# A change to a kernel

A Trainium2 kernel in raw Bass. Each change is traced through the code before it is run; then its result is given, and at the end why.

## The inputs

From the reference program:

~~~python
D_MODEL = 1024
BATCH = 1
SEQ = 1024
DEPTH = 1
HEAD_DIM = 64
BLOCK = 128
NEG_INF = -1e30
A_HEADS = 8
A_KV_HEADS = 2
A_WINDOW = 128
B_HEADS = 8
B_PATTERNS = ((128, 1), (512, 4), (2048, 16))
C_HEADS = 8
IDX_HEADS = 4
IDX_DIM = 64
TOPK_MAX = 256
D_HEADS = 8
N_BRANCH = 4
BRANCH_WIDTH = 8 * HEAD_DIM
N_ALIBI_HEADS = A_HEADS + B_HEADS + C_HEADS
D_FF = 2816
CONV_WIDTH = 3
LN_EPS = 1e-5
DEEPNORM_ALPHA = (2 * DEPTH) ** 0.25
DEEPNORM_BETA = (8 * DEPTH) ** -0.25
IN_SPLIT_SIZES = (
    A_HEADS * HEAD_DIM, A_KV_HEADS * HEAD_DIM, A_KV_HEADS * HEAD_DIM,
    B_HEADS * HEAD_DIM, B_HEADS * HEAD_DIM, B_HEADS * HEAD_DIM,
    C_HEADS * HEAD_DIM, HEAD_DIM, HEAD_DIM, IDX_HEADS * IDX_DIM, IDX_DIM, IDX_HEADS,
    D_HEADS * HEAD_DIM, D_HEADS * HEAD_DIM, D_HEADS * HEAD_DIM, D_HEADS,
)
IN_WIDTH = sum(IN_SPLIT_SIZES)
kernel_name = "hybrid_gated_parallel_mixer_deepnorm"
_drawn_inputs = setup_inputs
def setup_inputs(seed: int = 0) -> dict:
    key = jax.random.key(seed)
    ks = jax.random.split(key, 17)
    nrm = lambda k, shape, scale: jax.random.normal(k, shape, jnp.float32) * scale
    return {
        "x": nrm(ks[0], (BATCH, SEQ, D_MODEL), 1.0),
        "w_in": nrm(ks[1], (DEPTH, D_MODEL, IN_WIDTH), D_MODEL ** -0.5),
        "b_forget": jnp.linspace(1.0, 6.0, D_HEADS, dtype=jnp.float32)[None] + nrm(ks[2], (DEPTH, D_HEADS), 0.1),
        "sinks": nrm(ks[3], (DEPTH, A_HEADS), 0.5),
        "w_branch": nrm(ks[4], (DEPTH, N_BRANCH, BRANCH_WIDTH, D_MODEL), BRANCH_WIDTH ** -0.5),
        "w_gate": nrm(ks[5], (DEPTH, D_MODEL, N_BRANCH * D_MODEL), D_MODEL ** -0.5),
        "b_gate": nrm(ks[6], (DEPTH, N_BRANCH * D_MODEL), 0.1),
        "w_out": nrm(ks[7], (DEPTH, D_MODEL, D_MODEL), DEEPNORM_BETA * D_MODEL ** -0.5),
        "ln1_g": 1.0 + nrm(ks[8], (DEPTH, D_MODEL), 0.02),
        "ln1_b": nrm(ks[9], (DEPTH, D_MODEL), 0.02),
        "w_up": nrm(ks[10], (DEPTH, D_MODEL, D_FF), D_MODEL ** -0.5),
        "w_ffn_gate": nrm(ks[11], (DEPTH, D_MODEL, D_FF), D_MODEL ** -0.5),
        "conv_w": nrm(ks[12], (DEPTH, CONV_WIDTH, D_FF), CONV_WIDTH ** -0.5),
        "conv_b": nrm(ks[13], (DEPTH, D_FF), 0.02),
        "w_down": nrm(ks[14], (DEPTH, D_FF, D_MODEL), DEEPNORM_BETA * D_FF ** -0.5),
        "ln2_g": 1.0 + nrm(ks[15], (DEPTH, D_MODEL), 0.02),
        "ln2_b": nrm(ks[16], (DEPTH, D_MODEL), 0.02),
    }
def setup_inputs(seed=0):
    import zlib
    import numpy as np
    out = dict(_drawn_inputs(seed))
    spreads = {}
    factors = {'sinks': 6.62,
     'b_gate': 7.101,
     'ln1_g': 2.854,
     'ln1_b': 2.708,
     'conv_b': 8.0,
     'ln2_g': 2.863,
     'ln2_b': 2.858}
    for name, (base, spread) in spreads.items():
        noise = np.random.default_rng([zlib.crc32(name.encode()), seed]).standard_normal(out[name].shape)
        drawn = base * np.exp(spread * noise) if base else spread * noise
        out[name] = jnp.asarray(drawn.astype(out[name].dtype))
    for name, factor in factors.items():
        out[name] = (out[name] * factor).astype(out[name].dtype)
    return out
~~~

## The kernel

This version passes the check below. Parts that the changes do not touch are left out, as marked.

~~~python
import math
from contextlib import ExitStack
import numpy as np
import concourse.bass as bass
from concourse import mybir
F32 = mybir.dt.float32
F32R = mybir.dt.float32r
BF16 = mybir.dt.bfloat16
U32 = mybir.dt.uint32
U8 = mybir.dt.uint8
ALU = mybir.AluOpType
ACT = mybir.ActivationFunctionType
P = 128
D_MODEL = 1024
SEQ = 1024
NTOK = SEQ // P
NKT = D_MODEL // P
HALF = 512
HD = 64
HEADS = 8
BRANCH_WIDTH = HEADS * HD
IDX_HEADS = 4
TOPK = 256
D_FF = 2816
NFF = D_FF // P
NCONV = 3
H_SLOTS = 8
# ... lines 28 to 30 left out
A, B, C, D = range(4)
# ... lines 32 to 38 left out
SLOPES = {A: SLOPE[0::3], B: SLOPE[1::3], C: SLOPE[2::3]}
SCALE = HD ** -0.5
IW_ROW = HD + HEADS
DIST0 = SEQ - P
FIRST_TOPK = TOPK // P
# ... lines 44 to 49 left out
PT_SLOTS = 3
# ... lines 51 to 61 left out
    def next(self, k=1):
        self.n += k
        return self.n
# ... lines 65 to 87 left out
BANK_OF = [sorted(set(_banks), key=_banks.index).index(g) for g in _banks]
# ... lines 89 to 91 left out
    return br in (B, D) or (br, pr) == (A, 0)
# ... lines 93 to 109 left out
    elif br in (B, D):
# ... lines 111 to 127 left out
    if br in (B, D):
        return g == 1 or (pr < PAIRS - 1 and g in (7, 18))
    return g == 3 and (br, pr) != (C, 0)
def topk_at(br, g):
    return {B: (4, 5, 7, 8, 9, 12, 16, 18, 20), A: (1, 3, 8)}.get(br, ()).count(g)
def steps():
    out = [("x",), ("ik_f_iw",), ("iq", 0), ("iq", 1), ("iw",), ("scores",)]
    for nb, br in enumerate(BRANCH_ORDER):
        if br == C:
# ... lines 137 to 144 stand in the diff
        out += [("v_c",)] if br == C else [("v", br, 0)]
        out += [("attn", br, pr) for pr in range(PAIRS)]
        out += [("osplit", br), ("merge", br, nb == 0)]
    out += [("outproj",), ("up",), ("down",)]
# ... lines 149 to 155 left out
def build_layer(nc, x, w_in, b_forget, sinks, w_branch, w_gate, b_gate, w_out, ln1_g, ln1_b,
# ... lines 157 to 159 left out
    def sem(name):
        return ctx.enter_context(nc.semaphore(name))
    def sb(name, shape, dt=F32, scope=ctx):
        return scope.enter_context(nc.sbuf_tensor(name, shape, dt))
    with ctx:
        act_hi = sb("act_hi", [P, NKT, SEQ], F32R)
        act_lo = sb("act_lo", [P, NKT, SEQ], F32R)
# ... lines 167 to 171 left out
        gate_bias = sb("gate_bias", [P, 4 * NKT])
        convw = sb("convw", [P, NCONV, NFF])
        convb = sb("convb", [P, NFF])
# ... lines 175 to 177 left out
        heads = sb("heads", [P, 8, SEQ], F32R, mixer)
        o_t = sb("o_t", [P, 4, SEQ], F32, mixer)
        score = sb("score", [P, SC_COLS], F32, mixer)
        prob = sb("prob", [P, 3, SEQ], F32, mixer)
        pt_hi = sb("pt_hi", [P, PT_SLOTS, HALF], F32R, mixer)
        pt_lo = sb("pt_lo", [P, PT_SLOTS, HALF], F32R, mixer)
# ... lines 184 to 186 left out
        o_top = sb("o_top", [P, HALF], F32, mixer)
        ident_b = sb("ident_b", [P, P], BF16, mixer)
        causal_b = sb("causal_b", [P, P], BF16, mixer)
        causal_neg = sb("causal_neg", [P, P], F32, mixer)
        iw_t = sb("iw_t", [P, NTOK, IDX_HEADS], F32, mixer)
        forget = sb("forget", [P, 1], F32, mixer)
# ... lines 193 to 198 stand in the diff
        gelu_s = sb("gelu_s", [P, SEQ], F32, ffn)
        ffn.close()
        projection = ExitStack()
        wo_late = sb("wo_late", [P, 2, 4, D_MODEL], F32R, projection)
        wo_early = sb("wo_early", [P, 2, 4, D_MODEL], F32R, projection)
# ... lines 204 to 206 left out
        pair = [ctx.enter_context(nc.psum_tensor(f"pair{k}", [P, 1024], F32)) for k in range(2)]
        chunk2 = ctx.enter_context(nc.psum_tensor("chunk2", [P, 1024], F32))
        obank2 = ctx.enter_context(nc.psum_tensor("obank2", [P, 1024], F32))
        chunk = [chunk2[:, 0:HALF], chunk2[:, HALF:1024]]
        obank = [obank2[:, 0:HALF], obank2[:, HALF:1024]]
        c_dram = nc.dram_tensor("c_forget", [HEADS, SEQ], F32, kind="Internal").ap()
        x_loaded = [sem(f"x_loaded{t}") for t in range(NTOK)]
        params_loaded = sem("params_loaded")
        late_params = sem("late_params")
        ident_ready = sem("ident_ready")
        consts_ready = sem("consts_ready")
        raw_loaded = [sem(f"raw_loaded{k}") for k in range(2)]
        hi_ready = sem("hi_ready")
        lo_ready = sem("lo_ready")
        down_used = sem("down_used")
        pair_full = [sem(f"pair_full{k}") for k in range(2)]
        pair_free = [sem(f"pair_free{k}") for k in range(2)]
        q_placed = sem("q_placed")
# ... lines 225 to 230 stand in the diff
        obank_free = sem("obank_free")
        act_part = sem("act_part")
        vec_step = sem("vec_step")
        act_step = sem("act_step")
        pool_step = sem("pool_step")
        exp_done = sem("exp_done")
        rsum_ready = sem("rsum_ready")
        prob_ready = sem("prob_ready")
        pv_used = sem("pv_used")
        vec_part = sem("vec_part")
        c_ready = sem("c_ready")
        c_stored = sem("c_stored")
        c_bias = [sem(f"c_bias{k}") for k in range(2)]
        bias_used = sem("bias_used")
        split_done = sem("split_done")
        ln_loaded = sem("ln_loaded")
        out_ready = sem("out_ready")
        scaled = sem("scaled")
        out_shifted = sem("out_shifted")
        out_stored = sem("out_stored")
        block = ctx.enter_context(nc.Block())
        junk = {where: free.bitcast(U8).rearrange("p (s x) -> p s x", s=2) for where, free in
                (("merge", o_top[:, :]), (B, mid[:, 6, 0:HALF]), (A, prob[:, 0, HALF:SEQ]))}
        v_view = heads[:, 6:8, :].rearrange("p s x -> p (s x)").rearrange(
            "p (t h c) -> p t h c", h=2, c=P)
# ... lines 256 to 261 stand in the diff
        ring_list = []
        split_order = []
        tile_released = []
        def ln_stat(t):
# ... lines 266 to 284 left out
        def half_cols(h):
            return slice(h * HALF, (h + 1) * HALF)
# ... lines 287 to 295 left out
        def w_tile(src, c0, cols, kt=NKT):
# ... lines 297 to 340 left out
        for step in STEPS:
# ... lines 342 to 350 left out
        def split_into(part, g):
            kt, cols, k_out = ring_list[g]
            return (w_hi, w_lo)[part][:, split_index[g] % 2, 0:kt * cols] if k_out is None else wo_tile(part, k_out)
        @block.tensor
        def _(pe):
            ring, chunks, obanks, pvs = Tally(), Tally(), Tally(), Tally()
            tiles, halves, splits, probs = (Tally(), Tally()), Tally(), Tally(), Tally()
# ... lines 358 to 364 stand in the diff
                u = chunks.next() - 1
                if u >= 2:
                    pe.wait_ge(chunk_free, u - 1)
                return chunk[u % 2]
            def weights(kt, cols):
                g = ring.next() - 1
                pe.wait_ge(hi_ready, g + 1)
                pe.wait_ge(lo_ready, g + 1)
                n = split_index[g]
                return ring_view(w_hi, n, kt, cols), ring_view(w_lo, n, kt, cols)
# ... lines 375 to 377 left out
            def project_parts(tile, x_hi, x_lo, kt=NKT, cols=P, arriving=False):
                hi, lo = weights(kt, cols)
                dst = next_pair(tile)
                use = tiles[tile].n
                for s in range(0, SEQ, HALF):
                    for k in range(kt):
                        if arriving and s == 0:
                            pe.wait_ge(split_done, splits.next())
                        for n, (w, a) in enumerate(((hi, x_hi), (hi, x_lo), (lo, x_hi))):
                            last = nc.tensor.matmul(dst[0:cols, s:s + HALF], w[:, k, :], a[:, k, s:s + HALF],
                                                    start=(k == 0 and n == 0), stop=(k == kt - 1 and n == 2))
                        if k % 2 == 1 and (s == 0 or k < kt - 1):
                            yield
                last.then_inc(pair_full[tile], 1)
                tile_released.append((pair_full[tile], use))
            def project_halves():
                hi, lo = weights(NKT, P)
                for s in (0, HALF):
# ... lines 396 to 398 left out
                    for k in range(NKT):
                        for n, (w, a) in enumerate(((hi, act_hi), (hi, act_lo), (lo, act_hi))):
                            last = nc.tensor.matmul(pair[1][:, s:s + HALF], w[:, k, :], a[:, k, s:s + HALF],
                                                    start=(k == 0 and n == 0), stop=(k == NKT - 1 and n == 2))
                        if k == NKT - 1:
                            last.then_inc(half_full, 1)
# ... lines 405 to 410 stand in the diff
                        between(1)
                    t = next_chunk()
                    for j in range(4):
                        last = nc.tensor.transpose(t[:, j * P:(j + 1) * P],
                                                   src[:, (4 * c + j) * P:(4 * c + j + 1) * P], ident[:])
                    last.then_inc(chunk_full, 1)
            def stacked_scores(tile, q, k_hi, k_lo, n, mask_at=None, at=0, beside=0):
                dst = next_pair(tile, beside)[:, at:SEQ]
                for s, m in pieces(n):
                    masked = mask_at is not None and s <= mask_at < s + m
                    nc.tensor.matmul(dst[:, s:s + m], q, k_hi[:, s:s + m], start=True, stop=False)
                    last = nc.tensor.matmul(dst[:, s:s + m], q, k_lo[:, s:s + m], start=False, stop=not masked)
                    if masked:
                        last = nc.tensor.matmul(dst[:, mask_at:mask_at + P], ident_b[:], causal_b[:],
                                                start=False, stop=True)
                last.then_inc(pair_full[tile], 1)
            def scores(br, pr, u):
                h, e, i, k0, n = units_of(br, pr)[u]
                kv = {A: h // 4, C: 0}.get(br, e)
                stacked_scores(0, heads[:, e, i * P:(i + 1) * P],
                               heads[:, 2 + 2 * kv, k0 * P:k0 * P + n], heads[:, 3 + 2 * kv, k0 * P:k0 * P + n],
                               n, i * P if br == D else None, score_at(br, u), scores_beside(br, pr, u))
            def attention(br, pr, filler):
# ... lines 434 to 436 left out
                def transposes(j, c):
# ... lines 438 to 441 left out
                    for kb, halves in group_chunks(br, j)[c]:
                        for w in halves:
                            s = (kb - units[2 * j + w][3]) * P
                            last = nc.tensor.transpose(t[:, at:at + P], prob_slot(br, 2 * j + w)[:, s:s + P], ident[:])
                            at += P
                    last.then_inc(chunk_full, 1)
                def values(j, c):
# ... lines 449 to 455 left out
                    slot = (pvs.next() - 1) % PT_SLOTS
                    pe.wait_ge(chunk_free, chunk_base[j] + c + 1)
                    at = 0
                    for b, (kb, halves) in enumerate(chunks_of[c]):
# ... lines 460 to 463 left out
                        for w, part in enumerate((pt_hi, pt_lo)):
                            last = nc.tensor.matmul(obank[BANK_OF[j] % 2][:, q0:q0 + width], v,
# ... lines 466 to 469 left out
                    if c < len(chunks_of) - 1 or not BANK_EDGE[j][1]:
                        last.then_inc(pv_used, 1)
                    else:
                        last.then_inc(obank_full, 1)
                def fill(parts):
                    for _ in range(parts):
                        next(filler, None)
                chunk_base = chunk_bases(br, pr, chunks.n)
                if (br, pr) == (C, 0):
                    fill(2)
                    scores(br, pr, 0)
                    scores(br, pr, 1)
                if pr == 0:
                    scores(br, pr, 2)
# ... lines 484 to 493 stand in the diff
                    fill(2)
                for g in range(len(stream) + 2):
                    j, c = stream[g] if g < len(stream) else (NGROUPS, 1)
                    for p, u in asked(br, pr, g):
# ... lines 498 to 505 left out
                    if g == 2:
                        pe.wait_ge(chunk_free, chunk_base[1])
# ... lines 508 to 524 left out
            for at, step in enumerate(STEPS):
                kind = step[0]
                if kind == "x":
                    first = []
                    for t in range(NTOK):
                        pe.wait_ge(x_loaded[t], 16)
                        for c in range(2):
                            dst = next_chunk()
                            for j in range(4):
                                k = 4 * c + j
                                last = nc.tensor.transpose(dst[:, j * P:(j + 1) * P],
                                                           mid[:, t, k * P:(k + 1) * P], ident[:])
                            last.then_inc(chunk_full, 1)
                        if t == NTOK // 2 - 1:
                            pe.wait_ge(chunk_free, chunks.n)
# ... lines 540 to 543 left out
                    pe.wait_ge(chunk_free, chunks.n)
                    for tile in first:
                        for _part in tile:
                            pass
                    early.update((at + 1, at + 2))
# ... lines 549 to 556 stand in the diff
                        next(tile)
                    scores(step[1], step[2], 0)
                    next(tile)
                    next(tile)
                    scores(step[1], step[2], 1)
                    for _part in tile:
                        pass
                elif kind == "kv_c":
                    project(1, act_hi, act_lo)
                elif kind == "iw":
                    pe.wait_ge(pair_free[0], tiles[0].n - 1)
                    transpose_tokens(staged)
                elif kind == "v_c":
# ... lines 570 to 583 stand in the diff
                    for dt in range(1, NKT):
                        project(gate_tile(dt), act_hi, act_lo)
                        if step[1] == D and dt >= 4:
                            skip_wo_tile()
                        project(branch_tile(dt - 1), o_hi, o_lo, kt=O_TILES, arriving=dt == 1)
                    project(branch_tile(NKT - 1), o_hi, o_lo, kt=O_TILES)
                elif kind == "outproj":
                    for _k in range(4, NKT):
                        skip_wo_tile()
                    def transpose_x1(t):
                        pe.wait_ge(split_done, merged + NKT + t + 1)
                        for c in range(2):
                            dst = next_chunk()
                            for j in range(4):
                                k = 4 * c + j
                                last = nc.tensor.transpose(dst[:, j * P:(j + 1) * P],
                                                           mid[:, t, k * P:(k + 1) * P], ident[:])
                            last.then_inc(chunk_full, 1)
                    merged = splits.n
                    for t in range(NTOK):
                        dst = next_pair((t + 1) % 2)
                        for k in range(NKT):
# ... lines 606 to 609 left out
                            for m, (a, w) in enumerate(((act_hi, 0), (act_hi, 1), (act_lo, 0))):
                                for s in (0, HALF):
                                    last = nc.tensor.matmul(dst[:, s:s + HALF], a[:, k, t * P:(t + 1) * P],
# ... lines 613 to 632 left out
                elif kind == "down":
                    banks = [pair[1], pair[0], chunk2, obank2]
                    for half in range(2):
# ... lines 636 to 640 left out
                        for t, k in order:
# ... lines 642 to 654 left out
                            hi, lo = rows[k]
                            slot = (half * NFF + k) % H_SLOTS
                            for s in (0, HALF):
                                for m, (l, r) in enumerate(((h_hi, hi), (h_hi, lo), (h_lo, hi))):
                                    last = nc.tensor.matmul(banks[t][:, s:s + HALF],
# ... lines 660 to 672 left out
        def _(sp):
            ring = Tally()
            def load_weights(source):
                dram, kt, cols, _k = source
                g = ring.next() - 1
                if g >= 2:
                    sp.wait_ge(lo_ready, g - 1)
# ... lines 680 to 685 left out
            for t in range(NTOK):
# ... lines 687 to 689 left out
                sp.dma_start(mid[:, t, :], x[0, t * P:(t + 1) * P, :]).then_inc(x_loaded[t], 16)
            def forget_bias(h):
                if h == 0:
                    sp.wait_ge(c_stored, 16)
                sp.wait_ge(bias_used, h + 1)
                sp.dma_start((bias, dist)[h % 2][:, :], c_dram[h].partition_broadcast(P)
                             ).then_inc(c_bias[h % 2], 16)
            for step in STEPS[3:]:
                late = step[0] == "attn" and step[1] == D and 0 < step[2] < PAIRS - 1
                for n, source in enumerate(ring_sources(step)):
# ... lines 700 to 705 stand in the diff
                if step[0] == "attn" and step[1] == D:
                    if step[2] < PAIRS - 1:
                        forget_bias(2 * step[2] + 2)
                    else:
                        forget_bias(2 * step[2] + 1)
                if step[0] == "outproj":
                    for t in range(NTOK):
                        sp.wait_ge(split_done, O_SPLITS + t + 1)
                        sp.dma_start(mid[:, t, :], x[0, t * P:(t + 1) * P, :]).then_inc(x_loaded[t], 16)
            for t in range(NTOK):
                if 4 <= t < NTOK - 1:
                    sp.wait_ge(out_shifted, t - 3)
                else:
                    sp.wait_ge(out_ready, min(t + 1, 5))
                sp.dma_start(out[0, t * P:(t + 1) * P, :], mid[:, t, :]).then_inc(out_stored, 16)
            sp.wait_ge(out_stored, 16 * NTOK)
        @block.scalar
        def _(act):
            ring, chunks, obanks, pts, vparts = Tally(), Tally(), Tally(), Tally(), Tally()
            tiles, halves, staged_at = (Tally(), Tally()), Tally(), {}
# ... lines 726 to 737 left out
            def ahead():
                if ring.n < len(ring_list):
                    split_weights()
# ... lines 741 to 743 left out
            def pair_in(k):
                act.wait_ge(pair_full[k], tiles[k].next())
                return pair[k]
# ... lines 747 to 753 left out
            def part(dst, src, func=ACT.Copy, **kw):
                nc.scalar.activation(dst, src, func, **kw).then_inc(act_part, 1)
# ... lines 756 to 780 left out
            def q_hi(br, pr, e, src, cols=slice(0, SEQ)):
                part(heads[0:HD, e, cols], src, scale=q_scale(br, 2 * pr + e))
            def k_hi(e, src, rows=(0, 1), cols=slice(0, SEQ)):
                for r in rows:
                    part(heads[r * HD:(r + 1) * HD, 2 + 2 * e, cols], src)
# ... lines 786 to 859 left out
            for step in STEPS:
                kind = step[0]
                if kind == "x":
                    for t in range(NTOK):
                        if t == 3:
                            split_weights(2)
                        for c in range(2):
                            src = chunk_in()
                            part(act_hi[:, 4 * c:4 * c + 4, t * P:(t + 1) * P],
                                 src.rearrange("p (k t) -> p k t", k=4))
# ... lines 870 to 894 stand in the diff
                        act.wait_ge(vec_part, vparts.next())
                        nc.scalar.activation(prob[rows, 0, :], prob[rows, 0, :], ACT.Exp, scale=-1.0
                                             ).then_inc(act_step, 1)
                        act.wait_ge(act_step, 1)
# ... lines 899 to 932 stand in the diff
                    act.wait_ge(obank_free, obanks.n)
                    part(o_hi[:, O_TILES - 1, :], o_t[:, O_TILES - 1, :])
                elif kind == "merge":
                    first = split_index[ring.n - 1] - 1
                    for dt in range(NKT):
                        src = pair_in(gate_tile(dt))
                        ahead_of(first + max(2 * dt - 1, 0) + 2)
                        if step[2] and dt == 0:
                            act.wait_ge(late_params, 16 * (2 + NCONV))
                        if dt >= 2:
                            act.wait_ge(pair_free[1], tiles[1].n)
# ... lines 944 to 956 left out
                elif kind == "outproj":
                    for k in range(NKT):
                        act.wait_ge(pair_free[branch_tile(k)], tiles[branch_tile(k)].n - (k < NKT - 2))
# ... lines 960 to 1066 left out
        def _(dve):
# ... lines 1068 to 1074 left out
            def pair_in(k):
                dve.wait_ge(pair_full[k], tiles[k].next())
                return pair[k]
# ... lines 1078 to 1084 left out
            def act_wrote():
                dve.wait_ge(act_part, parts.next())
# ... lines 1087 to 1124 left out
            def topk_distances():
# ... lines 1126 to 1128 left out
                for i in range(FIRST_TOPK, NTOK):
# ... lines 1130 to 1143 left out
                    yield
                    own(nc.vector.scalar_tensor_tensor(left, s, limit[:, b:b + 1], left, ALU.is_lt, ALU.add))
                    yield
                    own(nc.vector.scalar_tensor_tensor(s, left, HUGE, dist[:, DIST0 - i * P:SEQ], ALU.mult, ALU.max))
                    yield
# ... lines 1149 to 1167 stand in the diff
                if HEAD_EDGE[u][0]:
                    dve.wait_ge(pair_free[0], tiles[0].n)
                    if br == A and e == 0 and pr > 0:
                        for head in range(2):
# ... lines 1172 to 1174 left out
                scale = 1.0
# ... lines 1176 to 1181 left out
                else:
                    scale = SLOPES[C][h]
                    add = dist_a[:, 2 * P - n:2 * P] if i < FIRST_TOPK else score[:, SC_OFF[i]:SC_OFF[i] + n]
                src = pair_in(0)[:, score_at(br, u):SEQ]
                nc.vector.tensor_tensor_reduce(
                    out=prob_slot(br, u)[:, 0:n], in0=src[:, 0:n], in1=add, scale=scale,
                    scalar=sink_neg[:, h:h + 1] if br == A else 3e38, op0=ALU.add, op1=ALU.min,
                    accum_out=att_stat(0, u)).then_inc(pair_free[0], 1)
                if br == D and HEAD_EDGE[u][1]:
                    dve.wait_ge(pair_free[0], tiles[0].n)
# ... lines 1192 to 1197 left out
            def q_lo(br, pr, e, src, cols=slice(0, SEQ)):
                act_wrote()
                return nc.vector.scalar_tensor_tensor(
                    heads[HD:P, e, cols], src, q_scale(br, 2 * pr + e),
                    heads[0:HD, e, cols].bitcast(F32), ALU.mult, ALU.subtract)
            def k_lo(e, src, rows=(0, 1), cols=slice(0, SEQ)):
                for r in rows:
                    last = lo_part(heads[r * HD:(r + 1) * HD, 3 + 2 * e, cols], src,
                                   heads[r * HD:(r + 1) * HD, 2 + 2 * e, cols], len(rows) if r == rows[0] else 0)
                return last
            def place(br, pr, what, h):
# ... lines 1209 to 1212 left out
                elif what == "q0" and br in (A, C):
                    ins = q_lo(br, pr, 0, half_in(h)[0:HD, :], half_cols(h))
# ... lines 1215 to 1307 left out
            def lo_part(dst, src, hi, waits=1):
                for _ in range(waits):
                    act_wrote()
                return nc.vector.scalar_tensor_tensor(dst, src, 1.0, hi.bitcast(F32), ALU.mult, ALU.subtract)
# ... lines 1312 to 1342 left out
            def topk_parts(parts, where):
                topk_where[0] = where
                if where == "merge" and obanks.n:
                    dve.wait_ge(obank_free, obanks.n)
# ... lines 1347 to 1349 left out
            for step in STEPS:
# ... lines 1351 to 1353 left out
                if kind == "kv_c":
                    topk_parts(10 ** 6, "merge")
                    own(nc.vector.tensor_copy(dist_a[:], dist[:, SEQ - 2 * P:SEQ]))
                if kind == "x":
                    for t in range(NTOK):
                        for c in range(2):
                            src = chunk_in()
# ... lines 1361 to 1371 stand in the diff
                elif kind == "iq":
# ... lines 1373 to 1385 stand in the diff
                    k_lo(1, src[HD:P, :]).then_inc(pair_free[k], 1)
# ... lines 1387 to 1395 stand in the diff
                        forget_sums()
                elif kind in ("iw", "v_c"):
                    for c in range(2):
                        t = chunk_in().rearrange("p (t c) -> p t c", c=P)
                        b = slice(4 * c, 4 * c + 4)
                        if kind == "v_c":
                            lo_part(v_view1[:, b, HD:P], t[:, :, HD:P], v_view1[:, b, 0:HD]).then_inc(chunk_free, 1)
                        else:
                            nc.vector.tensor_copy(iw_t[:, b, :], t[:, :, IW_ROW:IW_ROW + IDX_HEADS]).then_inc(chunk_free, 1)
                elif kind == "v":
                    if step[1] != D:
                        for e in range(2):
                            make_bias(step[1], step[2], e)
# ... lines 1409 to 1435 stand in the diff
                    for k in range(2, O_TILES):
                        lo_part(o_lo[:, k, :], o_t[:, k, :], o_hi[:, k, :], k - 2).then_inc(split_done, 1)
                elif kind == "merge":
                    def gated(dt):
                        gate, tile = prob[:, dt % 2, :], branch_tile(dt)
                        src = pair_in(tile)
                        if step[2]:
                            nc.vector.tensor_tensor(mid[:, dt, :], src[:, :], gate, ALU.mult).then_inc(pair_free[tile], 1)
                        else:
                            own(nc.vector.tensor_tensor(gate, src[:, :], gate, ALU.mult))
                            nc.vector.scalar_tensor_tensor(mid[:, dt, :], mid[:, dt, :], 1.0, gate, ALU.mult, ALU.add
                                                           ).then_inc(pair_free[tile], 1)
                    for dt in range(NKT):
                        tiles[gate_tile(dt)].next()
                        act_wrote()
                        signal(gate_tile(dt)).then_inc(pair_free[gate_tile(dt)], 1)
                        if step[1] == D and dt == NKT - 1:
                            for k in range(4):
                                lo_part(act_lo[:, k, :], mid[:, k, :], act_hi[:, k, :]).then_inc(split_done, 1)
# ... lines 1455 to 1494 left out
                elif kind == "down":
                    banks = [pair[1], pair[0], chunk2, obank2]
                    def residual(t):
# ... lines 1498 to 1506 left out
                        nc.vector.scalar_tensor_tensor(mid[:, t, :], mid[:, t, :], ALPHA, banks[t % 4][:, :],
                                                       ALU.mult, ALU.add).then_inc(free, k)
                        dve.wait_ge(free, (tiles[1], tiles[0], chunks, obanks)[t % 4].n)
# ... lines 1510 to 1527 left out
                            ln_scale(t - 2, 2).then_inc(scaled, 1)
                    own(ln_scale(NTOK - 1, 2))
                    ln_shift(NTOK - 1, 2).then_inc(out_ready, 1)
def bank_closes(br, j, c):
# ... lines 1532 to 1538 stand in the diff
        for j, c in chunk_stream(step[1]):
            if not bank_closes(step[1], j, c):
                pv += 1
                out.append(("pv", pv))
            else:
# ... lines 1544 to 1548 left out
def kernel(**inputs):
# ... lines 1550 to 1553 left out
    for name in _INS:
        a = np.ascontiguousarray(inputs[name])
        arrays[f"in_{name}"] = a
        args.append(nc.dram_tensor(f"in_{name}", a.shape, mybir.dt.from_np(a.dtype), kind="ExternalInput").ap())
    args.append(nc.dram_tensor("layer_out", (1, SEQ, D_MODEL), F32, kind="ExternalOutput").ap())
# ... lines 1559 to 1561 left out
~~~

## The check

Each version is built for the chip and then run in the instruction-level simulator with its race detector on. The run must end, and the outputs must be finite and agree with the reference within bounds. A version can fail by a data race, a semaphore race, a deadlock, NaN or inf, wrong values, a read of memory that it has not written, or a refusal by the build. The simulator fills memory that was never written with NaN and refuses most reads of bytes that still belong to an earlier tile.

## Change 1, to the kernel above

~~~diff
--- before.py
+++ after.py
@@ -137,8 +137,6 @@
             out += [("kv_c",)]
         if br == A:
             out += [("k", A, 0)]
-        if br == B:
-            out += [("lncount",)]
         out += [("q", br, 0)]
         if br in (B, D):
             out += [("k", br, 0)]
@@ -193,6 +191,10 @@
         sink = sb("sink", [P, HEADS], F32, mixer)
         sink_neg = sb("sink_neg", [P, HEADS], F32, mixer)
         mixer.close()
+        indexer = ExitStack()
+        sb("heads_of_pair", [P, 8, SEQ], F32R, indexer)
+        iq_t = sb("iq_t", [P, 4, SEQ], F32R, indexer)
+        indexer.close()
         ffn = ExitStack()
         h_t = sb("h_t", [P, NFF, SEQ], F32, ffn)
         conv_s = sb("conv_s", [P, SEQ], F32, ffn)
@@ -225,6 +227,7 @@
         k_placed = sem("k_placed")
         half_full = sem("half_full")
         half_free = sem("half_free")
+        relu_done = sem("relu_done")
         chunk_full = sem("chunk_full")
         chunk_free = sem("chunk_free")
         obank_full = sem("obank_full")
@@ -256,6 +259,8 @@
         v_view1 = heads[:, 6:8, :].rearrange("p s x -> p (s x)")[:, 0:NTOK * P].rearrange(
             "p (t c) -> p t c", c=P)
         staged = prob[:, 2, :]
+        ik_hi = pt_hi[:, 0:2, :].rearrange("p s x -> p (s x)")
+        ik_lo = pt_lo[:, 0:2, :].rearrange("p s x -> p (s x)")
         def stage(br):
             return {B: mid[:, 3, :], D: score[:, 3 * SEQ:4 * SEQ]}.get(br, staged)
         o_hi, o_lo = heads[:, 0:4, :], heads[:, 4:8, :]
@@ -358,7 +363,7 @@
             queries, keys = Tally(), Tally()
             def next_pair(k, beside=0):
                 u = tiles[k].next() - 1 - beside
-                if u >= 1:
+                if u >= 1 and beside <= 1:
                     pe.wait_ge(pair_free[k], u)
                 return pair[k]
             def next_chunk():
@@ -405,6 +410,27 @@
                         if k % 2 == 1:
                             yield
                     tile_released.extend([(half_full, u + 1)] * (s > 0))
+            def project_banks(banks, full):
+                hi, lo = weights(NKT, P)
+                for s in range(2):
+                    for k in range(NKT):
+                        for n, (w, a) in enumerate(((hi, act_hi), (hi, act_lo), (lo, act_hi))):
+                            last = nc.tensor.matmul(banks[s], w[:, k, :], a[:, k, half_cols(s)],
+                                                    start=(k == 0 and n == 0), stop=(k == NKT - 1 and n == 2))
+                        if k == NKT - 1:
+                            last.then_inc(full, 1)
+                        if k % 2 == 1:
+                            yield
+            def first_projections():
+                yield from project_parts(1, act_hi, act_lo)
+                yield True
+                pe.wait_ge(chunk_free, chunks.n)
+                chunks.next(2)
+                yield from project_banks(chunk, chunk_full)
+                tile_released.append((chunk_full, chunks.n))
+                obanks.next(2)
+                yield from project_banks(obank, obank_full)
+                tile_released.append((obank_full, obanks.n))
             def transpose_tokens(src, between=None):
                 for c in range(2):
                     if c == 1 and between is not None:
@@ -484,10 +510,14 @@
                     scores(br, pr, 3)
                 if beside_v(br, pr):
                     staged_all = (pair_free[1], tiles[1].n) if pr == 0 else (half_free, halves.n)
+                    if (br, pr) == (B, 0):
+                        staged_all = obank_free, obanks.n
+                        fill(1)
                     transposes(0, 0)
                     if pr == 0:
                         pe.wait_ge(*staged_all)
-                    fill(1)
+                    if (br, pr) != (B, 0):
+                        fill(1)
                     pe.wait_ge(*staged_all)
                     transpose_tokens(stage(br), fill)
                 else:
@@ -549,8 +579,14 @@
                 elif kind == "iq":
                     if at not in early:
                         project(0, act_hi, act_lo)
-                elif kind in ("q", "k"):
+                elif kind in ("q", "k") and step[1] != B:
                     project(role[kind, step[1]], act_hi, act_lo)
+                elif step == ("v", B, 0):
+                    pe.wait_ge(pair_free[0], tiles[0].n)
+                    pe.wait_ge(pair_free[1], tiles[1].n)
+                    pe.wait_ge(chunk_free, chunks.n)
+                    scores(B, 0, 0)
+                    scores(B, 0, 1)
                 elif kind == "v":
                     tile = project_parts(1, act_hi, act_lo)
                     for _part in range(NKT // 2 + 1):
@@ -570,14 +606,19 @@
                     pe.wait_ge(pair_free[1], tiles[1].n)
                     transpose_tokens(staged)
                 elif kind == "scores":
+                    tiles_of_b = first_projections()
+                    next(tiles_of_b)
+                    next(tiles_of_b)
                     pe.wait_ge(consts_ready, 1)
-                    pe.wait_ge(chunk_free, chunks.n)
                     pe.wait_ge(pair_free[0], tiles[0].n)
-                    pe.wait_ge(pair_free[1], tiles[1].n)
                     for i in range(FIRST_TOPK, NTOK):
                         for h in range(IDX_HEADS):
-                            stacked_scores((h + 1) % 2, heads[:, (0, 1, 4, 5)[h], i * P:(i + 1) * P],
-                                           heads[:, 2, :], heads[:, 3, :], (i + 1) * P)
+                            n = IDX_HEADS * (i - FIRST_TOPK) + h
+                            if n >= 1:
+                                pe.wait_ge(relu_done, n)
+                            stacked_scores(0, iq_t[:, h, i * P:(i + 1) * P], ik_hi, ik_lo, (i + 1) * P,
+                                           beside=n + 1)
+                            next(tiles_of_b, None)
                 elif kind == "attn":
                     attention(step[1], step[2], filler_of(step[1], step[2]))
                 elif kind == "merge":
@@ -700,6 +741,14 @@
                     if n == 1 and late:
                         forget_bias(2 * step[2] + 1)
                     load_weights(source)
+                if step == ("attn", B, 0):
+                    sp.dma_start(gate_bias[:, :], b_gate[0].rearrange("(c p) -> p c", p=P),
+                                 allow_slow_non_contiguous=True).then_inc(late_params, 16)
+                    sp.dma_start(convb[:, :], conv_b[0].rearrange("(c p) -> p c", p=P),
+                                 allow_slow_non_contiguous=True).then_inc(late_params, 16)
+                    for j in range(NCONV):
+                        sp.dma_start(convw[:, j, :], conv_w[0, j].rearrange("(c p) -> p c", p=P),
+                                     allow_slow_non_contiguous=True).then_inc(late_params, 16)
                 if step == ("v", D, 0):
                     forget_bias(0)
                     forget_bias(1)
@@ -870,25 +919,26 @@
                 elif kind == "iq":
                     src = pair_in(1 - step[1])
                     for e in range(2):
-                        part(heads[0:HD, (0, 4)[step[1]] + e, :], src[e * HD:(e + 1) * HD, :], scale=SCALE)
+                        part(iq_t[0:HD, 2 * step[1] + e, :], src[e * HD:(e + 1) * HD, :], scale=SCALE)
                     ahead()
                     if step[1] == 0:
                         act.wait_ge(c_ready, 1)
                         act.dma_start(c_dram, prob[HD:HD + HEADS, 0, :]).then_inc(c_stored, 16)
-                elif kind == "q":
-                    src = pair_in(step[1] in (B, D))
+                elif kind == "q" and step[1] != B:
+                    src = pair_in(step[1] == D)
                     for e in range(2):
                         q_hi(step[1], step[2], e, src[e * HD:(e + 1) * HD, :])
                     ahead()
-                elif kind == "k":
+                elif kind == "k" and step[1] != B:
                     src = pair_in(step[1] == A)
                     for e in range(2):
                         k_hi(e, src[e * HD:(e + 1) * HD, :])
                     ahead()
                 elif kind in ("ik_f_iw", "kv_c"):
                     src = pair_in(kind == "kv_c")
+                    hi = ik_hi if kind == "ik_f_iw" else heads[:, 2, :]
                     for r in range(2):
-                        part(heads[r * HD:(r + 1) * HD, 2, :], src[0:HD, :])
+                        part(hi[r * HD:(r + 1) * HD, :], src[0:HD, :])
                     ahead()
                     if kind == "ik_f_iw":
                         rows = slice(HD, HD + HEADS)
@@ -899,34 +949,38 @@
                         part(prob[rows, 0, :], prob[rows, 0, :], ACT.Ln, bias=1.0)
                 elif kind == "iw":
                     chunks.next(2)
-                    act.dma_start(gate_bias[:, :], b_gate[0].rearrange("(c p) -> p c", p=P),
-                                  allow_slow_non_contiguous=True).then_inc(late_params, 16)
-                    act.dma_start(convb[:, :], conv_b[0].rearrange("(c p) -> p c", p=P),
-                                  allow_slow_non_contiguous=True).then_inc(late_params, 16)
-                    for j in range(NCONV):
-                        act.dma_start(convw[:, j, :], conv_w[0, j].rearrange("(c p) -> p c", p=P),
-                                      allow_slow_non_contiguous=True).then_inc(late_params, 16)
                 elif kind == "v_c":
                     for c in range(2):
                         t = chunk_in().rearrange("p (t c) -> p t c", c=P)
                         part(v_view1[:, 4 * c:4 * c + 4, 0:HD], t[:, :, HD:P])
                 elif kind == "v":
-                    tiles[1].next()
+                    if step[1] != B:
+                        tiles[1].next()
                     for u in range(2):
                         exps(step[1], step[2], u)
                 elif kind == "scores":
-                    n_s = 0
                     for i in range(FIRST_TOPK, NTOK):
                         n = (i + 1) * P
                         for h in range(IDX_HEADS):
-                            k = (h + 1) % 2
-                            src = pair_in(k)
-                            if n_s < 2:
+                            unit = IDX_HEADS * (i - FIRST_TOPK) + h
+                            src = pair_in(0)
+                            if unit < 2:
                                 act.wait_ge(c_stored, 16)
                             else:
-                                act.wait_ge(pair_free[k], tiles[k].n - 1)
-                            part(prob[:, n_s % 2, 0:n], src[:, 0:n], ACT.Relu)
-                            n_s += 1
+                                act.wait_ge(pair_free[0], tiles[0].n - 2)
+                            nc.scalar.activation(prob[:, unit % 2, 0:n], src[:, 0:n], ACT.Relu).then_inc(relu_done, 1)
+                            if unit in (8, 9):
+                                q = pair_in(1) if unit == 8 else q
+                                e = unit - 8
+                                q_hi(B, 0, e, q[e * HD:(e + 1) * HD, :])
+                            elif unit in (16, 17):
+                                if unit == 16:
+                                    act.wait_ge(chunk_full, chunks.next(2))
+                                e = unit - 16
+                                k_hi(e, chunk2[e * HD:(e + 1) * HD, :])
+                            elif unit in (10, 18):
+                                ahead()
+                    obanks.next(2)
                 elif kind == "attn":
                     attention(step[1], step[2])
                 elif kind == "osplit":
@@ -1149,19 +1203,30 @@
             def ln_counts():
                 count, tmp, di = mid[:, 0, :], mid[:, 1, :], mid[:, 2, :].bitcast(U32)
                 own(nc.vector.tensor_scalar(mid[:, 3, :], dist[:], 4096.0, None, ALU.min))
+                yield
                 own(nc.vector.tensor_copy(di, mid[:, 3, :]))
+                yield
                 own(nc.vector.tensor_scalar(count, dist[:], 128.0, None, ALU.is_le))
+                yield
                 for window, dil in ((512, 4), (2048, 16)):
                     own(nc.vector.tensor_scalar(tmp.bitcast(U32), di, dil - 1, None, ALU.bitwise_and))
+                    yield
                     own(nc.vector.tensor_copy(mid[:, 4, :], tmp.bitcast(U32)))
+                    yield
                     own(nc.vector.tensor_scalar(mid[:, 4, :], mid[:, 4, :], 0.0, None, ALU.is_equal))
+                    yield
                     own(nc.vector.scalar_tensor_tensor(tmp, dist[:], float(window), mid[:, 4, :],
                                                        ALU.is_le, ALU.mult))
+                    yield
                     own(nc.vector.tensor_tensor(count, count, tmp, ALU.add))
+                    yield
                 own(nc.vector.tensor_scalar(tmp, count, 0.0, HUGE, ALU.is_equal, ALU.mult))
+                yield
                 for c in (2, 3):
                     own(nc.vector.tensor_scalar(mid[:, 4, :], count, float(c), -math.log(c), ALU.is_equal, ALU.mult))
+                    yield
                     own(nc.vector.tensor_tensor(tmp, tmp, mid[:, 4, :], ALU.add))
+                    yield
             def biased(br, pr, u):
                 units = units_of(br, pr)
                 h, e, i, k0, n = units[u]
@@ -1361,11 +1426,11 @@
                             k = slice(4 * c, 4 * c + 4)
                             lo_part(act_lo[:, k, t * P:(t + 1) * P], src.rearrange("p (k t) -> p k t", k=4),
                                     act_hi[:, k, t * P:(t + 1) * P]).then_inc(chunk_free, 1)
-                elif kind == "q":
+                elif kind == "q" and step[1] != B:
                     if step == ("q", D, 0):
                         dve.wait_ge(pair_free[0], tiles[0].n)
                         signal().then_inc(bias_used, 2)
-                    k = step[1] in (B, D)
+                    k = step[1] == D
                     src = pair_in(k)
                     q_lo(step[1], step[2], 0, src[0:HD, :])
                     q_lo(step[1], step[2], 1, src[HD:P, :]).then_inc(pair_free[k], 1)
@@ -1373,13 +1438,12 @@
                     k = 1 - step[1]
                     src = pair_in(k)
                     for e in range(2):
-                        slot = (0, 4)[step[1]] + e
                         act_wrote()
                         last = nc.vector.scalar_tensor_tensor(
-                            heads[HD:P, slot, :], src[e * HD:(e + 1) * HD, :], SCALE,
-                            heads[0:HD, slot, :].bitcast(F32), ALU.mult, ALU.subtract)
+                            iq_t[HD:P, 2 * step[1] + e, :], src[e * HD:(e + 1) * HD, :], SCALE,
+                            iq_t[0:HD, 2 * step[1] + e, :].bitcast(F32), ALU.mult, ALU.subtract)
                     last.then_inc(pair_free[k], 1)
-                elif kind == "k":
+                elif kind == "k" and step[1] != B:
                     k = step[1] == A
                     src = pair_in(k)
                     k_lo(0, src[0:HD, :])
@@ -1387,9 +1451,9 @@
                 elif kind in ("ik_f_iw", "kv_c"):
                     k = kind == "kv_c"
                     src = pair_in(k)
+                    hi, lo = (heads[:, 2, :], heads[:, 3, :]) if k else (ik_hi, ik_lo)
                     for r in range(2):
-                        lo_part(heads[r * HD:(r + 1) * HD, 3, :], src[0:HD, :],
-                                heads[r * HD:(r + 1) * HD, 2, :], 2 * (1 - r))
+                        lo_part(lo[r * HD:(r + 1) * HD, :], src[0:HD, :], hi[r * HD:(r + 1) * HD, :], 2 * (1 - r))
                     nc.vector.tensor_copy(staged, src[:, :]).then_inc(pair_free[k], 1)
                     if kind == "ik_f_iw":
                         dve.wait_ge(pair_free[k], tiles[k].n)
@@ -1409,27 +1473,49 @@
                     for u in range(2):
                         biased(step[1], step[2], u)
                     inverse(step[1], 0)
-                    src = pair_in(1)
-                    nc.vector.tensor_copy(stage(step[1]), src[:, :]).then_inc(pair_free[1], 1)
+                    if step[1] == B:
+                        dve.wait_ge(obank_full, obanks.next())
+                        nc.vector.tensor_copy(stage(B)[:, half_cols(1)], obank[1]).then_inc(obank_free, 1)
+                    else:
+                        src = pair_in(1)
+                        nc.vector.tensor_copy(stage(step[1]), src[:, :]).then_inc(pair_free[1], 1)
                 elif kind == "scores":
+                    counts = ln_counts()
                     for i in range(FIRST_TOPK, NTOK):
                         n = (i + 1) * P
                         s = score[:, SC_OFF[i]:SC_OFF[i] + n]
                         for h in range(IDX_HEADS):
-                            k = (h + 1) % 2
-                            pair_in(k)
-                            act_wrote()
-                            r = prob[:, h % 2, 0:n]
+                            unit = IDX_HEADS * (i - FIRST_TOPK) + h
+                            tiles[0].next()
+                            dve.wait_ge(relu_done, unit + 1)
+                            r = prob[:, unit % 2, 0:n]
                             w = iw_t[:, i, h:h + 1]
                             if h == 0:
                                 ins = nc.vector.tensor_scalar(s, r, w, None, ALU.mult)
                             else:
                                 ins = nc.vector.scalar_tensor_tensor(s, r, w, s, ALU.mult, ALU.add)
-                            ins.then_inc(pair_free[k], 1)
-                            dve.wait_ge(pair_free[k], tiles[k].n)
+                            ins.then_inc(pair_free[0], 1)
+                            dve.wait_ge(pair_free[0], tiles[0].n)
+                            if unit in (8, 9):
+                                q = pair_in(1) if unit == 8 else q
+                                e = unit - 8
+                                ins = q_lo(B, 0, e, q[e * HD:(e + 1) * HD, :])
+                                if e == 1:
+                                    ins.then_inc(pair_free[1], 1)
+                            elif unit in (16, 17):
+                                if unit == 16:
+                                    dve.wait_ge(chunk_full, chunks.next(2))
+                                e = unit - 16
+                                ins = k_lo(e, chunk2[e * HD:(e + 1) * HD, :])
+                                if e == 1:
+                                    ins.then_inc(chunk_free, 2)
+                            else:
+                                next(counts, None)
                         own(nc.vector.tensor_tensor(s[:, n - P:n], s[:, n - P:n], causal_neg[:], ALU.add))
-                elif kind == "lncount":
-                    ln_counts()
+                    for _part in counts:
+                        pass
+                    dve.wait_ge(obank_full, obanks.next())
+                    nc.vector.tensor_copy(stage(B)[:, half_cols(0)], obank[0]).then_inc(obank_free, 1)
                 elif kind == "attn":
                     attention(step[1], step[2])
                 elif kind == "osplit":
@@ -1532,7 +1618,7 @@
     return BANK_EDGE[j][1] and c == len(group_chunks(br, j)) - 1
 def released_chunks():
     out = []
-    pv = banks = 0
+    pv, banks = 0, 2
     for step in steps():
         if step[0] != "attn":
             continue
~~~

### Trace

1. Hunks in order.
 - `steps()`: `("lncount",)` dropped.
 - New scope `indexer`: `heads_of_pair` [P,8,SEQ] and `iq_t` [P,4,SEQ] F32R, opened after `mixer.close()`, so laid over mixer's space.
 - New semaphore `relu_done`.
 - `ik_hi`/`ik_lo`: views of `pt_hi`/`pt_lo` slots 0-1, 1024 columns.
 - PE `next_pair`: no wait when `beside > 1`.
 - PE `project_banks`, `first_projections`: q of B into pair[1], k into chunk2, v into obank2.
 - PE attention (B,0): `staged_all` is `obank_free`; `fill(1)` moved.
 - PE steps q, k, v of B; `scores` all on pair[0].
 - SP: late parameter DMAs after ("attn",B,0), taken from the ACT queue.
 - ACT: iq, q, k, ik, scores; relu signals `relu_done`.
 - DVE: `ln_counts` is a generator; scores, v, q, k follow.
 - `released_chunks`: banks starts at 2.

2. Where does `iq_t` lie? Mixer's first tensor is `heads` [P,8,SEQ], if lines 175-177 hold nothing of mixer; `heads_of_pair` has the same size. `iq_t` is then 4*1024*4 = 16 KiB, exactly `o_t` [P,4,SEQ] F32, which is mixer's second. `o_t` gets its first writes in B's attention, after the scores. Are the last `iq_t` reads ordered before them? The last scores matmul releases pair_full[0], ACT relus, DVE multiplies, and attention follows. The chain closes it.

3. `ik_hi` is `pt_hi` slots 0-1, 2*512 = 1024 columns. Attention's first pt write needs transposes of probs, which follow DVE's `biased` and exp, after all scores. Closed. For `kv_c`, ACT picks `heads[:,2,:]` and DVE picks the matching pair by `k`, which is true for kv_c. Consistent.

4. Pair[0] in the scores loop. `stacked_scores(0, ..., beside=n+1)`: u = tiles[0].next()-1-(n+1), where T is the count before the loop. At unit n the count becomes T+n+1, so u = T-1. For n=0, beside=1: wait pair_free[0] >= T-1, and PE has already waited for T. Later units skip it. Unit n waits `relu_done >= n`: the ACT read of unit n-1 is done before PE overwrites pair[0]. DVE does not read pair[0] here. Closed.
 Does pair_full[0] stay clean? Unit n+1's increment follows relu_done n+1, which follows ACT's wait for unit n. One incrementing engine.

5. Prob double buffer. ACT unit n writes prob[n%2] after `pair_free[0] >= tiles[0].n - 2`; tiles[0].n is T+n+1 after pair_in, so the wait is T+n-1, meaning units through n-2 are multiplied. Correct slot. For units 0 and 1, `c_stored` covers the DMA read of prob[:,0]; prob[:,1] is untouched by earlier printed readers other than forget sums. `staged` is prob slot 2, not written here. DVE waits `relu_done >= unit+1`. Correct.
 DVE's `tiles[0].next()` counts each unit, and `dve.wait_ge(pair_free[0], tiles[0].n)` fences its own accumulate chain on s. Good.

6. First pulls of `tiles_of_b`. project_parts(1) yields after k = 1,3,5,7 at s=0 and k = 1,3,5 at s=512: seven parts. The next pull increments pair_full[1] and reaches `yield True`. So yields 1-7 are parts and yield 8 is the True one. Two come before the loop; unit n pulls number n+3. pair_full[1] is issued in pull 8, at unit 5. Pull 9 (unit 6) enters the wait `chunk_free >= chunks.n`, covering the iw transposes, then the k bank. project_banks gives 4 yields per half, 8 in all: pulls 9-16, units 6-13. The last chunk_full increment is in pull 16, unit 13. Pulls 17-24, units 14-21, do v. Units total 4*6 = 24 (i=2..7), pulls through 26. Pull 25 ends the generator after the tile_released append. So all run.
 ACT's q at unit 8 waits pair_full[1], issued by PE at unit 5; k at unit 16 waits chunk_full, issued at unit 13. PE's scores at unit n need relu n, and the pulls' waits are on `chunk_free` at unit 6 and on the weights. No cycle there.

7. Weights ring: q, k, v of B must be split in that order, with two slots. Slots are refilled after the PE uses them (`tile_released`). ACT's `ahead()` after units 10 and 18 splits the next weights. Before the scores, how far has ACT split? ik, iq0, iq1 each call `ahead()`; with `split_weights(2)` in x, that gives 2+3 = 5 tiles: ik, iq0, iq1, q, k. v is ring index 5. Unit 10's `ahead()` splits v into the slot of iq1/q: index 5%2 = 1, q's being index 3%2 = 1. q is read until pull 8, released by pair_full[1], which is before. PE needs v at pull 17 (unit 14). ACT at unit 10 does `ahead()` without depending on PE past unit 10. Fine. Unit 18 splits index 6 into k's slot (index 4), released by chunk_full at unit 13. The append order of `tile_released` is q, k, v, matching ring order; k's entry is appended at pull 17. Does the wait value (chunk_full, chunks.n) match? chunks.n after +2 and two increments: yes. Previously the q and k steps gave two `ahead()` calls, now units 10 and 18: same count.

8. Is SP's load order unchanged? `load_weights` comes from `STEPS[3:]` and `ring_sources(step)`; the steps q, k, v of B are still in the list, after scores. SP waits `lo_ready >= g-1`, only splits, so it loads ahead irrespective. SP's `("attn",B,0)` DMAs come after its sources; the late_params total is 16*(2+3), as before.
 Where is `gate_bias` read? ACT merge waits late_params; only under `step[2] and dt == 0`, the first merge. Is B first in BRANCH_ORDER? obanks preset of 2 and `topk_at` under B suggest so. Fine in any order provided B's attention precedes.

9. DVE waits own q: the `act_wrote` Tally counts act_part in order. ACT parts in scores were relu parts and are now moved to relu_done; the parts are q_hi twice, k_hi 2 rows each. k_lo with rows (0,1) waits 2 for the first, matching. q_lo waits one each. Order equals ACT's order. heads slots written by q_hi/k_hi: no longer shared with iq, so nothing in heads is live. mid slots: `ln_counts` writes mid 0-4 and stage(B) is mid[:,3,:].
 mid held x: PE read mid in the x step, finished before `chunk_free`. Is mid[:,3,:] free before v's copy? Counts are drained before it. Counts total: 3+2*5+1+4 = 18 yields; 20 non-q/k units available, drained anyway. `dist`/consts are built earlier.

10. obank: v is half 0 then 1, two obank_full increments. DVE waits obank_full 1 at the end of scores and copies half 0; in v, waits 2 and copies obank[1]. obank_free gets 2. PE's (B,0) waits obank_free >= 2 before `transpose_tokens(stage(B))`. obanks Tallies: PE +2, ACT `obanks.next(2)`, DVE 1+1. Parity of obank use stays even. Could `obank_free` be incremented elsewhere, by ACT? Here only DVE increments it. PE in the same bank tensor writes obank[1] while DVE reads obank[0]: separate 2 KiB banks. `released_chunks` banks starts at 2, in line.
 DVE's copy of half 0 waits for PE at pull 20, unit 17: no cycle.

11. PE "v" for B: waits pair_free[0] all, pair_free[1] (q read), chunk_free (k read, +2). Then scores(B,0,0): heads q and k. q_lo/k_lo completion is carried by pair_free[1] and chunk_free; q_lo e=0 and k_lo e=0 precede on DVE in order. Does the increment on e=1 cover e=0's completion? DVE's next op starts after drain, per the Trainium skill's VectorE page on the pipeline flush; q_lo e=0 is followed by several ops before e=1. ACT's q_hi completion is known to DVE via act_part. ACT's read of pair[1] likewise. Covered.
 Is `scores(B,0,1)` placed by `beside`? Unchanged helper; the wait on u is satisfied. ACT in v skips `tiles[1].next()` for B: PE counted pair[1] once for q, ACT's pair_in(1) once at unit 8, DVE once. Previously q and v each took one (k pair 0). Pair[0] in k: dropped on all three.

12. In attention (B,0) `transposes(0, 0)` uses next_chunk with `chunks.n`, which includes +2 on PE, ACT (`chunks.next(2)`) and DVE. Chunk parity is even. `fill(1)` before transposes runs next projection parts into a filler tile; its pair or half: filler for pr 0 uses project_halves on pair[1], and q was freed by the wait at v. Its copy of stage no longer uses pair[1], so `staged_all` moves. The wait for half_free sits in omitted lines 396-398.

13. q_hi inside scores at ACT: `heads` columns written while DMA c_stored etc. do not touch heads. `ik` split at x step early: `early` runs tiles iq 0/1 in x; pt_hi is written only by ik. iq_t region aliasing o_t, o_t unwritten earlier: forget sums use prob. B's `make_bias` uses mid[:,1,:] after draining.

14. The riskiest new access is the reuse of `o_t` bytes by `iq_t`, closed by the pair_full, relu_done, pair_free chain, with pair[0]'s single buffer closed by `pe.wait_ge(relu_done, n)`. Counts agree for chunk, obank, pair and ring. No fault was found; omitted lines 175-177, 396-398 and the filler leave residual doubt. The forecast is a pass.

Verdict before the run: it passes the check (chance of passing: 77 in 100).

### Result

The version failed with a data race.

~~~text
RaceCondition: Single-core race (core 0)
READ(iw_t) without proper synchronization with prior op WRITE(iw_t) which is DVE instruction #29, but this READ is only synchronized with DVE instructions through #28.
Prior Instruction I-16940 : DVE TensorCopy wait:S[chunk_full]>=17 out=[dt.float32@iw_t_set:[[32, 128], [1, 16]]] in=[dt.float32@chunk2_set+72:[[1024, 128], [128, 4], [1, 4]]]  update:S[chunk_free]++1
Current Instruction I-16944 : DVE TensorScalarPtr wait:S[relu_done]>=1 out=[dt.float32@score_set:[[4224, 128], [1, 384]]] in=[dt.float32@prob_set:[[3072, 128], [1, 384]], dt.float32@iw_t_set+8:[[32, 128], [1, 1]]] op0=AluOpType.mult reverse0=False op1=AluOpType.bypass reverse1=False apply_transpose=False is_tensor_scalar_addr=False is_scalar_tensor_tensor=False is_tensor_tensor_scan=False negate_second_output=False  update:S[pair_free0]++1
~~~

## Trying a fix

The message names two DVE instructions: the writer, I-16940, is the `iw` step's first `tensor_copy` into `iw_t`, and the reader, I-16944, is unit 0's multiply, taking `iw_t[:, 2, 0:1]`. The reader waits `relu_done` >= 1 and is synchronized only through DVE #28, while the write is #29. Program order on DVE does not cover a read of a just-written scalar. The copy signals only `chunk_free`. Before the change, PE waited `chunk_free` >= `chunks.n` ahead of the first score, and pair_full carried that to ACT and DVE. The change removed that line; PE's replacement stands in `first_projections`, reached in pull 9, at unit 6. DVE therefore needs the order before unit 0. A wait on DVE itself supplies it and leaves PE's new overlap alone: 16 chunks of x plus 2 of `iw` make `chunks.n` 18.

~~~diff
--- before.py
+++ after.py
@@ -1482,4 +1482,5 @@
                 elif kind == "scores":
                     counts = ln_counts()
+                    dve.wait_ge(chunk_free, chunks.n)
                     for i in range(FIRST_TOPK, NTOK):
                         n = (i + 1) * P
~~~

Both `iw` copies have signalled once DVE sees 18, so every later read of `iw_t` is ordered. The wait depends only on DVE's own earlier increments, so no deadlock arises, and the next printed increment of `chunk_free` is DVE's at unit 17, after the wait. `pair_free[1]`, whose wait was also removed, remains covered by `next_pair(1)`. The risk is a second fault in the moved q, k and v of B or in the left-out attention lines. Chance of passing: 73 in 100.

The patched version passed the check.

The pass confirms that `iw_t` was the only fault the check found, and that the moved q, k and v of B and the left-out attention lines hid no second one for it; the patched version was not run on a chip. The patch cures the fault. It holds only DVE, for its own two copies, and keeps every part of the change. The deleted `pe.wait_ge(chunk_free, chunks.n)` before the first `stacked_scores` would be another place.

## Why change 1 failed

The deciding rule comes from the message: a DVE read needs a semaphore path from the DVE write or an explicit drain between them, and queue order does not count.

Likely only the checker objects. The c = 1 copy stands between write and read, and the Trainium skill's VectorE page measured that one intervening DVE op removes a stale `[P,1]` operand read. That is a measurement, not a guarantee.

The trace in hindsight. Step 5 failed. It took `dve.wait_ge(pair_free[0], tiles[0].n)` as the fence of the accumulate chain and checked `prob` and `s`, but never the third operand, `w = iw_t[:, i, h:h + 1]`. That wait comes after unit 0's op.

Step 6 saw the `chunk_free` wait arrive only at unit 6, "covering the iw transposes", and did not ask what the deleted copy of it had ordered. The diff prints the deletion, and the `iw` branch prints the copy with `.then_inc(chunk_free, 1)`. Following `iw_t` to its first read would have found no wait on that count.

Step 11 is also wrong in its reason. The VectorE page says the drain is not a data-visibility fence. The message counts DVE instructions in order ("through #28"), and the passing kernel's `q` branch puts one increment after two back-to-back `q_lo`, so the increment on e = 1 stands for e = 0 too. Here unit 9's op and DVE's wait on its `pair_free[0]` increment also come between the two `q_lo`, and unit 17's between the two `k_lo` calls. Only one op lies between, not "several".

Two slips of naming did not matter. In step 7, `iq1` has ring index 2 and so slot 0; v, at index 5, takes the slot of `iq0` and q. In step 13, `early.update((at + 1, at + 2))` marks `ik_f_iw` and iq 0, not iq 1.

To carry over. When a change removes, moves or delays a wait on one engine, list every buffer whose order another engine took through it, including small per-partition scalar operands, and look for a new semaphore path even where writer and reader share the DVE queue.
